# A change to a kernel

A Trainium2 kernel in raw Bass. Each change is traced through the code before it is run; then its result is given, and at the end why.

## The inputs

From the reference program:

~~~python
D_MODEL = 1024
BATCH = 1
SEQ = 1024
DEPTH = 1
DEC_BATCH = 8
DEC_SEQ = 4
PAST_LEN = 8192
PAGE_SIZE = 128
HEAD_DIM = 64
N_ATT_HEADS = 8
N_KV_HEADS = 2
KV_GROUP = N_ATT_HEADS // N_KV_HEADS
WINDOW = 128
ATT_BLOCK = WINDOW
N_RET_HEADS = 4
RET_QK_DIM = 64
RET_V_DIM = 128
RET_CHUNK = 128
N_MEM = 256
N_X_HEADS = 4
X_HEAD_DIM = D_MODEL // N_X_HEADS
X_WIDTH = N_X_HEADS * X_HEAD_DIM
D_FF = 4 * D_MODEL
RMS_EPS = 1e-6
GN_EPS = 1e-5
ATT_Q_W = N_ATT_HEADS * HEAD_DIM
ATT_KV_W = N_KV_HEADS * HEAD_DIM
RET_QK_W = N_RET_HEADS * RET_QK_DIM
RET_V_W = N_RET_HEADS * RET_V_DIM
MIX_OUT = ATT_Q_W + RET_V_W
IN_SIZES = (ATT_Q_W, ATT_KV_W, ATT_KV_W, RET_QK_W, RET_QK_W, RET_V_W, RET_V_W)
D_IN = sum(IN_SIZES)
kernel_name = "hymba_swa_sink_retention_step"
F32 = jnp.float32
_drawn_inputs = setup_inputs
def setup_inputs(seed: int = 0) -> dict:
    key = jax.random.key(seed)
    ks = jax.random.split(key, 32)
    def nrm(k, shape, scale):
        return jax.random.normal(k, shape, F32) * scale
    d = DEPTH
    return {
        'x_prompt': nrm(ks[0], (BATCH, SEQ, D_MODEL), 1.0),
        'x_sample': nrm(ks[1], (DEC_BATCH, DEC_SEQ, D_MODEL), 1.0),
        'mem_prompt': nrm(ks[2], (BATCH, N_MEM, D_MODEL), 1.0),
        'cache_win_k': nrm(ks[3], (d, DEC_BATCH, WINDOW, N_KV_HEADS, HEAD_DIM), 1.0),
        'cache_win_v': nrm(ks[4], (d, DEC_BATCH, WINDOW, N_KV_HEADS, HEAD_DIM), 1.0),
        'state_ret': nrm(ks[5], (d, DEC_BATCH, N_RET_HEADS, RET_QK_DIM, RET_V_DIM), 1.0),
        'cache_mem_k': nrm(ks[6], (d, DEC_BATCH, N_MEM, N_X_HEADS, X_HEAD_DIM), 1.0),
        'cache_mem_v': nrm(ks[7], (d, DEC_BATCH, N_MEM, N_X_HEADS, X_HEAD_DIM), 1.0),
        'g_mix': 1.0 + nrm(ks[8], (d, D_MODEL), 0.05),
        'w_in': nrm(ks[9], (d, D_MODEL, D_IN), D_MODEL ** -0.5),
        'attn_sinks': nrm(ks[10], (d, N_ATT_HEADS), 1.0),
        'ret_gn_g': 1.0 + nrm(ks[11], (d, N_RET_HEADS, RET_V_DIM), 0.05),
        'ret_gn_b': nrm(ks[12], (d, N_RET_HEADS, RET_V_DIM), 0.02),
        'w_out': nrm(ks[13], (d, MIX_OUT, D_MODEL), MIX_OUT ** -0.5),
        'g_xattn': 1.0 + nrm(ks[14], (d, D_MODEL), 0.05),
        'g_mem': 1.0 + nrm(ks[15], (d, D_MODEL), 0.05),
        'w_xq': nrm(ks[16], (d, D_MODEL, X_WIDTH), D_MODEL ** -0.5),
        'w_xk': nrm(ks[17], (d, D_MODEL, X_WIDTH), D_MODEL ** -0.5),
        'w_xv': nrm(ks[18], (d, D_MODEL, X_WIDTH), D_MODEL ** -0.5),
        'w_xo': nrm(ks[19], (d, X_WIDTH, D_MODEL), X_WIDTH ** -0.5),
        'g_mlp': 1.0 + nrm(ks[20], (d, D_MODEL), 0.05),
        'w_up': nrm(ks[21], (d, D_MODEL, D_FF), D_MODEL ** -0.5),
        'w_down': nrm(ks[22], (d, D_FF, D_MODEL), D_FF ** -0.5),
        'g_final': 1.0 + nrm(ks[23], (D_MODEL,), 0.05),
    }
def setup_inputs(seed=0):
    import zlib
    import numpy as np
    out = dict(_drawn_inputs(seed))
    spreads = {}
    factors = {'ret_gn_b': 6.893, 'g_xattn': 8.0}
    for name, (base, spread) in spreads.items():
        noise = np.random.default_rng([zlib.crc32(name.encode()), seed]).standard_normal(out[name].shape)
        drawn = base * np.exp(spread * noise) if base else spread * noise
        out[name] = jnp.asarray(drawn.astype(out[name].dtype))
    for name, factor in factors.items():
        out[name] = (out[name] * factor).astype(out[name].dtype)
    return out
~~~

## The kernel

This version passes the check below. Parts that the changes do not touch are left out, as marked.

~~~python
from contextlib import ExitStack
import numpy as np
import concourse.bass as bass
from concourse import mybir
from concourse.alu_op_type import AluOpType as ALU
ACT = mybir.ActivationFunctionType
AX = mybir.AxisListType
F32 = mybir.dt.float32
F32R = mybir.dt.float32r
ds = bass.ds
P = 128
D = 1024
# ... lines 13 to 17 left out
T = TP + TS
NCH = 3
# ... lines 20 to 23 left out
RH, RQ, RV = 4, 64, 128
# ... lines 25 to 27 left out
FC = 4
# ... lines 29 to 43 left out
PHASES = 2 * FC - 1
# ... lines 45 to 48 left out
N_ALL = PHASES * N_JOB
# ... lines 50 to 119 left out
        before = self.n
# ... lines 121 to 129 left out
def layer(nc, io):
    with ExitStack() as ctx:
# ... lines 132 to 221 left out
        xn, _ = place("xn", [P, KB, T], at=at_x)
        tops, _ = place("tops", [P, 2, 2, KH, HT], F32R, at=at_xl)
        ch, _ = place("ch", [P, KB, T], at=at_y)
# ... lines 225 to 270 left out
        def split_lo(dve, u, q):
            dve.wait_ge(s_whi, u + 1)
            dve.tensor_tensor(wlo[:, q], raw_of(u, q), whi[:, q].bitcast(F32), ALU.subtract).then_inc(s_wlo, 1)
        def product(pe, u, q, c, hi, lo, w, before=None, bank=None, count=1, last_block=None, halfway=None, ready=None):
# ... lines 275 to 296 left out
        def unit(pe, u, q, hi, lo, before=None, chunks=range(NCH), ready=None):
# ... lines 298 to 340 left out
        s_xn, XN_FROM = s_krz, NQ
        s_thi, s_tlo, T_FROM = s_hi, s_lo, KB + 2
        s_tadd, TADD_FROM = s_rst, NQ
        s_jhi, s_jlo, J_FROM = s_fhi, s_flo, 7 * KB
        s_hadd, HADD_FROM = s_rg, RH * NCH
# ... lines 346 to 354 left out
        s_relu, s_h = S("mlp_relu"), S("mlp_hidden")
# ... lines 356 to 426 left out
        def split_count(ph, i, g):
            return T_FROM + 2 * (7 * ph + i) + g + 1
        def added_count(ph, i, g):
            return TADD_FROM + 8 * ph + 2 * (i - 2) + g + 1
        def hidden_count(f, i, p):
            return 16 * f + {1: 0, 4: 4, 5: 8, 6: 12}[i] + p + 1
        def quarter(t, k, h, g=None):
            a, n = (KH * k, KH) if g is None else (KH * k + 2 * g, 2)
            return t[:, a:a + n, h * HT:(h + 1) * HT]
        def operand(ph, i, g):
            if i in (0, 1, 6):
                return quarter(ch if ph % 2 else xn, int(i > 0), int(i == 6), g)
            if ph % 2:
                return quarter(ch, int(i == 4), int(i != 4), g)
            return tt[:, 2 * g:2 * g + 2, :]
# ... lines 442 to 469 left out
        def split_at(j):
            ph, r = divmod(j, N_JOB)
            if r not in SPLIT_AT or ph >= PHASES:
                return None
            i, g = SPLIT_AT[r]
            if i == 7:
                return (ph + 1, 0, g) if ph + 1 < PHASES else None
            return ph, i, g
        @block.sync
        def _(sp):
# ... lines 480 to 490 left out
            def first_unit(u):
# ... lines 492 to 495 left out
                elif f in ("mk", "mv"):
# ... lines 497 to 543 left out
            for ph in range(1, PHASES):
# ... lines 545 to 553 left out
            sp.wait_ge(s_tlo, split_count(PHASES - 1, 5, 1))
# ... lines 555 to 570 left out
        def _(pool):
            st = Steps(pool, s_pool)
            def squares(m, parts):
                for n, (a, b, done) in enumerate(parts):
# ... lines 575 to 578 left out
                    else:
# ... lines 580 to 582 left out
                        last = pool.tensor_tensor(ss[:, a:b], ss[:, a:b], sq[:, 0:b - a], ALU.add)
# ... lines 584 to 618 left out
            for n in range(1, NQ):
                pool.wait_ge(s_vt, n + 1)
                wait(pool, s_wo, 2 * n - 2)
                pool.tensor_tensor(vstep[:, n % 2, :], vtok[:, n % 4, :], vtok[:, (n - 1) % 4, :], ALU.subtract).then_inc(s_vstep, 1)
# ... lines 623 to 676 left out
            pool.dma_start(sst[:].rearrange("p b j e -> p (b j) e"), state_rows(io["state_ret"])).then_inc(s_sst, 16)
            ret_root(5)
            gated(0, range(3))
            ret_root(6)
            gated(0, (3,))
            pool.wait_ge(S("smp_var"), 1)
            pool.tensor_tensor(grs_s, gvar_s, mhalf[:, 0:1], ALU.pow).then_inc(S("smp_rstd"), 1)
            gated(1, range(3))
            ret_root(7)
            gated(1, (3,))
            gated(2, range(RH))
            pool.wait_ge(S("smp_affine"), 4)
            pool.tensor_tensor(smz[:, 10:14, :], rfs[:], za[:, 6:10, TP:T], ALU.mult).then_inc(S("smp_gated"), 1)
            pool.wait_ge(s_rstate, RH * NQ)
            for e in range(2):
                pool.dma_start(io["p_ret"][0, 0].rearrange("(j h) d e -> h d j e", h=2)[e], state[e * RQ:(e + 1) * RQ, :, e, :]).then_inc(s_pret, 16)
            pool.wait_ge(s_flo, PIECES + 3 * KB)
            for k in range(4, KB):
                pool.dma_start(hT[:, k, :], spill[k]).then_inc(s_back[1], 16)
            pool.wait_ge(S("smp_state"), 2)
            pool.dma_start(state_rows(io["s_ret"]), sst[:].rearrange("p b j e -> p (b j) e")).then_inc(S("smp_state_stored"), 16)
            def residual_squares(u0, before, last_chunk=False):
                def body(u):
                    for q in range(2):
                        if not (isinstance(u, int) and u == u0 and q == 0):
                            pool.wait_ge(s_ss, before + (u - u0) + q)
                        m = u - u0 + q
                        if isinstance(u, int) and u == U_OUT:
                            squares(m, halves((s_ev, O_BEFORE + 5 + q)))
                        elif last_chunk:
                            squares(m, [(2 * CW, T, (s_ev, chunks_before(u + q + 1)))])
                        else:
                            squares(m, halves((s_ev, chunks_before(u + q + 1))))
                body(u0)
                st.loop(1, 3, lambda i: body(i * 2 + u0))
                if u0 < U_END - 8:
                    body(u0 + 6)
                    return
                for i in range(2 * NCH):
                    pool.wait_ge(s_ss, before + 6 + i)
                    squares(6 + i % 2, [(i // 2 * CW, (i // 2 + 1) * CW, (s_ev, E_BEFORE + i + 1))])
            residual_squares(U_OUT, 0)
            pool.wait_ge(s_mm, chunks_before(U_XQ))
            pool.wait_ge(s_mout, 48)
            pool.dma_start(mkT[:].rearrange("p k t -> p (k t)"), mkT_d).then_inc(s_xld, 16)
            pool.dma_start(mv[:], io["p_mem_v"].rearrange("l b (t p) h d -> p (l b t) (h d)", p=P)).then_inc(s_xld, 16)
            pool.wait_ge(s_ev, chunks_before(U_XO))
            pool.tensor_copy(xqs[:], xq[:, :, TP:T]).then_inc(S("sx_q_kept"), 1)
            pool.wait_ge(S("sx_q_kept"), 1)
            def xo_squares(m):
                u = U_XO + m
                pool.wait_ge(s_ss, KB + m)
                squares(m, [(0, CW, (s_ev, chunks_before(u) + 2)), (CW, 2 * CW, (s_ev, chunks_before(u) + 3))])
            pool.wait_ge(s_xol, 10)
            for b in range(2):
                sx_load(pool, b, "cache_mem_k", 2 * b, lambda slot: s_kl[slot])
            pool.wait_ge(s_xol, 12)
            pool.wait_ge(s_xs, XSC)
            for b in range(2):
                sx_load(pool, b, "cache_mem_v", values_at(b), lambda slot: s_kl[slot])
            pool.wait_ge(s_xpT, XSC)
            pool.memset(qxm[:], 0.0).then_inc(S("sx_q_kept"), 1)
            pool.wait_ge(S("sx_q_kept"), 2)
            for t in range(DT):
                pool.tensor_copy(own_columns(qxm, t), xqs[:, :, t:TS:DT]).then_inc(S("sx_q_kept"), 1)
            pool.wait_ge(s_xo, 2 * XH)
            pool.memset(pxm[:], 0.0).then_inc(S("sx_p_cleared"), 1)
            for b in range(2, NB):
                pool.wait_ge(s_kT, 2 * b - 2)
                sx_load(pool, b, "cache_mem_k", b % 2 * 2, lambda slot: s_kl[slot])
                if b in (4, 6):
                    xo_squares(b // 2 - 2)
            for b in range(2, 4):
                pool.wait_ge(s_kT, 2 * (NB - 3 + b))
                sx_load(pool, b, "cache_mem_v", values_at(b), lambda slot: s_kl[slot])
            for m in range(2, KB):
                xo_squares(m)
            residual_squares(U_XB, 2 * KB, last_chunk=True)
            def w_sum(ph, i, p):
                j = {2: 0, 3: 2, 5: 4, 6: 3}[i]
# ... lines 757 to 791 stand in the diff
                    if ph % 2 and 14 <= r < 18:
                        p = r - 14
                        pool.wait_ge(s_jev, evacuated(ph, 3, p))
                        pool.tensor_tensor(hT[:, KH + p, 0:HT], hT[:, KH + p, 0:HT], vsum[p][:], ALU.add).then_inc(s_hadd, 1)
                    if ph % 2 and 18 <= r < 22:
                        p = r - 18
                        pool.tensor_tensor(hT[:, KH + p, HT:T], hT[:, KH + p, HT:T], vsum[p][:], ALU.add).then_inc(s_hadd, 1)
                    if ph % 2 and 22 <= r < 26:
                        p = r - 22
                        pool.wait_ge(s_jev, evacuated(ph, 5, p))
                        pool.tensor_tensor(hT[:, p, HT:T], hT[:, p, HT:T], usum[:, p, :], ALU.subtract).then_inc(s_hadd, 1)
            residual_squares(U_END - 8, 3 * KB)
        @block.scalar
        def _(act):
            def copy(out, in_):
                return act.activation(out, in_, ACT.Copy)
            def prep_hi(m, dst, g, done):
                act.wait_ge(*done)
                act.activation(row(dst, m), row(hT, m), ACT.Copy, scale=gains[:, g, ds(m, 1)]).then_inc(s_hi, 1)
            def root(n):
                act.wait_ge(s_ev, chunks_before({2: U_OUT, 3: U_XO}[n]))
                for c in range(NCH):
                    act.wait_ge(s_nmm, 3 * (n - 1) + c + 1)
                    act.activation(rstd[:, c * CW:(c + 1) * CW], ps[:, 2 + c, 0:CW], ACT.Sqrt, scale=1.0 / D, bias=small[:, 4:5]).then_inc(s_root, 1)
            def ahead(u, q):
                split_hi(act, u + q + 1, 1 - q)
            with nc.allow_non_contiguous_dma(reason="a vector of 1024 onto the partitions"):
                act.dma_start(gains[:, G_MIX, :], io["g_mix"][0].rearrange("(k p) -> p k", p=P)).then_inc(s_first, 16)
            def x_keep(t):
                w = P if t < NQ else TS
                act.wait_ge(s_xT, t + 1)
                copy(hT[:, 0:4, t * P:t * P + w], ps[:, 2 + 2 * (t % 2), :].rearrange("p (k t) -> p k t", k=4)[:, :, 0:w]).then_inc(s_xea, 1)
            def first_hi(g):
                for k in range(KB):
                    act.wait_ge(s_xea if k < 4 else s_xed, min(3 * g + 3, XT))
                    act.activation(xhi[:, k, group(g)], hT[:, k, group(g)], ACT.Copy, scale=gains[:, G_MIX, k:k + 1]).then_inc(s_fhi, 1)
            def square(n, w, in_):
                wait(act, s_sqx, n)
                act.activation(ss[0:w, 0:D], in_, ACT.Square, accum_out=sqx[0:w, n:n + 1]).then_inc(s_sqx, 1)
            def square_x(t):
                w = P if t < NQ else TS
                square(t, w, xin[0:w, t, :])
            def rstd_x(g):
                act.wait_ge(s_nmm, g + 1)
                w = group(g).stop - group(g).start
                copy(rstd[:, group(g)], ps[:, SPREAD[g], 0:w]).then_inc(s_rstd, 1)
            act.wait_ge(S("dve_constants"), 3)
            copy(small[:, 5:6], small[:, 4:5]).then_inc(S("dve_constants"), 1)
            act.wait_ge(s_first, 32)
            for t in range(3):
                x_keep(t)
            split_hi(act, 0, 0)
            first_hi(0)
            square_x(0)
            x_keep(3)
            split_hi(act, 1, 1)
            square_x(1)
            square_x(2)
            x_keep(4)
            x_keep(5)
            first_hi(1)
            x_keep(6)
            rstd_x(0)
            square_x(3)
            square_x(4)
            x_keep(7)
            x_keep(8)
            square_x(5)
            first_hi(2)
            split_hi(act, 2, 0)
            rstd_x(1)
            for t in range(6, XT):
                square_x(t)
            act.wait_ge(s_tab, 16 * N_TABS)
            square(XT, P, memx[:, 0, :])
            rstd_x(2)
            square(XT + 1, P, memx[:, 1, :])
            split_hi(act, U_MK, 1)
            act.wait_ge(s_xT, XT + 1)
            for k in range(KB):
# ... lines 872 to 1102 left out
            def operand_hi(ph, i, g):
# ... lines 1104 to 1106 left out
                if i in (2, 3, 4, 5):
                    act.wait_ge(s_tadd, added_count(ph, i, g))
                elif ph == 0 and i < 2:
                    act.wait_ge(s_xn, XN_FROM + KH * i + 2 * g + 2)
                elif ph % 2:
                    act.wait_ge(s_h, hidden_count(ph // 2, {0: 1, 1: 4, 6: 5}[i], 2 * g + 1))
                copy(split_of(ph, i, 0)[:, 2 * g:2 * g + 2, :], operand(ph, i, g)).then_inc(s_thi, 1)
# ... lines 1114 to 1118 left out
            def hidden(f, i, p, src, kept=None):
                k, h = {1: (0, 0), 4: (1, 0), 5: (1, 1), 6: (0, 1)}[i]
                done = act.activation(cell(ch, k, h, p), src, ACT.Relu)
                done.then_inc(s_relu if kept is None else kept, 1)
                if kept is None:
                    act.wait_ge(s_relu, hidden_count(f, i, p) - KH * (f + 1))
                else:
                    act.wait_ge(kept, C11_FROM + KH * f + p + 1)
                act.activation(cell(ch, k, h, p), cell(ch, k, h, p), ACT.Square).then_inc(s_h, 1)
            def hidden_of(j):
                ph, r = divmod(j, N_JOB)
                i, p = JOBS[r]
                if ph % 2 == 0 and i in (4, 5, 6):
                    k, h = {4: (1, 0), 5: (1, 1), 6: (0, 1)}[i]
                    act.wait_ge(s_jev, evacuated(ph, i, p) - (1 if i == 5 else 0))
                    hidden(ph // 2, i, p, cell(ch, k, h, p))
            def last_hi(i, p):
                k, h = {1: (0, 0), 4: (1, 0), 5: (1, 1), 6: (0, 1)}[i]
                act.wait_ge(s_h, hidden_count(FC - 1, i, p))
                copy(xhi[:, KH * k + p, h * HT:(h + 1) * HT], ch[:, KH * k + p, h * HT:(h + 1) * HT]).then_inc(s_fhh, 1)
# ... lines 1139 to 1152 left out
            for j in range(N_ALL + 1):
                ph, r = divmod(j, N_JOB)
                if j > 0:
                    i, p = JOBS[(j - 1) % N_JOB]
                    f = (j - 1) // N_JOB
                    if i == 0:
                        act.wait_ge(s_job, j)
                        copy(two(usum[:, p, :]) if f % 2 else cell(ch, 0, 1, p), pair_out(p)).then_inc(s_uc, 1)
# ... lines 1161 to 1169 left out
                final = ph >= PHASES - 1 and (r > 24 or ph == PHASES)
                if not final and j > 1:
                    hidden_of(j - 2)
                if ph == PHASES - 1 and 17 <= r < 21:
                    last_hi(1, r - 17)
                if ph == PHASES - 1 and 21 <= r < 25:
                    last_hi(4, r - 21)
                if final:
                    if r == 25:
                        hidden_of(j - 2)
                    p = r - 25 if ph < PHASES else 3
# ... lines 1181 to 1226 left out
        def _(pe):
# ... lines 1228 to 1729 left out
            for j in range(N_ALL):
# ... lines 1731 to 1746 left out
                elif i > 1:
# ... lines 1748 to 1750 left out
                for c in range(2):
                    out = ps[:, PAIR_BANK[p] + c, 0:QT]
                    for k in range(KH):
                        if p == 0 and c == 0 and k % 2 == 0:
                            pe.wait_ge(s_tlo, split_count(ph, i, k // 2))
# ... lines 1756 to 1760 left out
            pe.wait_ge(s_jev, evacuated(PHASES - 1, 6, 1))
# ... lines 1762 to 1799 left out
        def _(dve):
            st = Steps(dve, s_dve)
            def prep_lo(m, n, hi, lo, g):
                dve.wait_ge(s_hi, n + 1)
                dve.scalar_tensor_tensor(row(lo, m), row(hT, m), gains[:, g, ds(m, 1)], row(hi, m).bitcast(F32), ALU.mult, ALU.subtract).then_inc(s_lo, 1)
# ... lines 1805 to 1820 left out
            def added(m0):
                def f(u, q, c):
                    return dve.tensor_tensor(chunk(hT, u - m0, c), ps[:, (q + c) % 2, 0:CW], chunk(hT, u - m0, c), ALU.add)
# ... lines 1824 to 1842 left out
            def first_lo(g, blocks=range(KB)):
                for k in blocks:
# ... lines 1845 to 1849 left out
                    dve.scalar_tensor_tensor(xlo[:, k, group(g)], hT[:, k, group(g)], gains[:, G_MIX, k:k + 1], xhi[:, k, group(g)].bitcast(F32), ALU.mult, ALU.subtract).then_inc(s_flo, 1)
            def mean_squares(n, a, b):
                dve.wait_ge(s_sqx, b)
                dve.tensor_scalar(msx[:, a:b], sqx[:, a:b], 1.0 / D, EPS_N, ALU.mult, ALU.add).then_inc(s_ms, 1)
# ... lines 1854 to 1908 left out
            for k in range(KB):
                dve.wait_ge(s_fhi, 3 * KB + k // 2 * 2 + 2)
                dve.scalar_tensor_tensor(mnlo[:, k, :], ps[:, 2 + k // 2, (k % 2) * NM:(k % 2) * NM + NM], gains[:, G_MEM, k:k + 1], mnhi[:, k, :].bitcast(F32),
                                         ALU.mult, ALU.subtract).then_inc(s_flo, 1)
# ... lines 1913 to 1926 left out
            def softmax_tail(c0, n, probs, exp_sem, exp_n, out_sem, sink=True):
                dve.wait_ge(exp_sem, exp_n)
                if sink:
                    st.did(dve.tensor_tensor(wsum[:, c0:c0 + n], wsum[:, c0:c0 + n], wsink[:, c0:c0 + n], ALU.add))
# ... lines 1931 to 1936 left out
            def win_max(n, half):
# ... lines 1938 to 1940 left out
                for i in range(2):
                    for kv in range(NKV):
                        dve.scalar_tensor_tensor(sc[:, half, kv * 2 + i, seen(n)], dist[:, seen(n)], 8.0 * SLOPES[kv * G + half * 2 + i],
                                                 ps[:, 2 + kv, i * 2 * P + seen(n).start:(i + 1) * 2 * P], ALU.mult, ALU.add).then_inc(s_wsb, 1)
# ... lines 1945 to 1955 left out
                dve.tensor_tensor(low4, sink, top4, ALU.subtract).then_inc(s_wm, 1)
# ... lines 1957 to 1999 left out
            def stats(o_of, gst, gmv, gvar, var_sem, meanwhile=None):
# ... lines 2001 to 2008 left out
                dve.tensor_scalar(gvar, gmv.rearrange("p (h m) -> p h m", m=2)[:, :, 1], EPS_G, None, ALU.add).then_inc(var_sem, 1)
            def normed(o_of, onrm, gmv, grs, out_sem):
                for h in range(RH):
                    dve.tensor_scalar(onrm[:, h, :], o_of(h), gmv[:, 2 * h:2 * h + 1], grs[:, h:h + 1], ALU.subtract, ALU.mult).then_inc(out_sem, 1)
# ... lines 2013 to 2019 left out
            def ret_update(n):
                dve.wait_ge(s_rs, n + 1)
                for h in range(RH):
                    e, j = h % 2, h // 2
                    r = slice(e * RQ, (e + 1) * RQ)
                    dve.scalar_tensor_tensor(state[r, j, e, :], state[r, j, e, :], gl[r, j:j + 1], ps[r, 6, j * RV:(j + 1) * RV], ALU.mult, ALU.add).then_inc(s_rstate, 1)
# ... lines 2026 to 2029 left out
            def mixed_lo(c):
                x = prompt_chunk(c)
                for k in range(KB):
                    dve.wait_ge(s_fhi, PIECES + c * KB + k + 1)
                    dve.tensor_tensor(xlo[:, k, x], mixed_row(k)[:, x], xhi[:, k, x].bitcast(F32), ALU.subtract).then_inc(s_flo, 1)
# ... lines 2035 to 2037 left out
            def sample_max():
# ... lines 2039 to 2041 left out
                st.did(dve.tensor_reduce(wrec[:, 4:6], wdif.rearrange("p (k g) -> p k g", g=G), AX.X, ALU.add))
                dve.wait_ge(S("smp_scores"), 1)
                dve.tensor_tensor(ssc[:], ps[:, 2:4, 0:160], stable("bias").rearrange("p (k c) -> p k c", k=NKV), ALU.add).then_inc(S("smp_s_ready"), 1)
# ... lines 2045 to 2052 left out
                dve.tensor_tensor(wdif[:, 0:2], wrec[:, 4:6], wmax[:, 0:2], ALU.subtract).then_inc(S("smp_max"), 1)
# ... lines 2054 to 2056 left out
            for n in range(NQ):
# ... lines 2058 to 2070 left out
                if n == 6:
# ... lines 2072 to 2076 left out
                    dve.tensor_scalar(gvar_s, gmv_s[:, 1:2], EPS_G, None, ALU.add).then_inc(S("smp_var"), 1)
# ... lines 2078 to 2094 left out
                if n == 6:
                    dve.wait_ge(S("smp_rstd"), 1)
                    dve.tensor_scalar(ons[:], os_[:], gmv_s[:, 0:1], grs_s, ALU.subtract, ALU.mult).then_inc(S("smp_normed"), 1)
# ... lines 2098 to 2102 left out
            def out_evacuate(q, c):
                dve.wait_ge(s_mm, O_BEFORE + 2 * c + q + 1)
                dve.tensor_tensor(hT[:, q, c * CW:(c + 1) * CW], ps[:, q, 0:CW], hT[:, q, c * CW:(c + 1) * CW], ALU.add).then_inc(s_ev, 1)
# ... lines 2106 to 2112 left out
            for i, m in ((0, 0), (4, 10)):
                dve.wait_ge(S("smp_hi"), i // 4 + 1)
                dve.tensor_tensor(xlo[:, i:i + 4, TP:T], smz[:, m:m + 4, :], xhi[:, i:i + 4, TP:T].bitcast(F32), ALU.subtract).then_inc(S("smp_lo"), 1)
# ... lines 2116 to 2124 left out
            for j in range(2):
                dve.scalar_tensor_tensor(sst[:, :, j, :], sst[:, :, j, :], stable("gl")[:, j:j + 1], bank(2, 4).rearrange("p (b j e) -> p b j e", b=NB, j=2)[:, :, j, :],
                                         ALU.mult, ALU.add).then_inc(S("smp_state"), 1)
# ... lines 2128 to 2139 left out
            def last_row_lo(c):
                x = slice(c * CW, (c + 1) * CW)
                dve.wait_ge(s_hi, KB + c)
                dve.scalar_tensor_tensor(ylo[:, KB - 1, x], hT[:, KB - 1, x], gains[:, G_X, KB - 1:KB], yhi[:, KB - 1, x].bitcast(F32), ALU.mult, ALU.subtract).then_inc(s_lo, 1)
# ... lines 2144 to 2162 left out
            def cross_lo(j, d):
                k = j // 2 * 2 + d
                dve.wait_ge(s_xoh, XRES - 4 + j % 2 * 2 + d + 1)
                dve.tensor_tensor(ylo[:, k, cross_half(j)], ps[:, cross_bank(j, d), :], yhi[:, k, cross_half(j)].bitcast(F32), ALU.subtract).then_inc(s_xol, 1)
            def kept_lo(k):
                dve.wait_ge(s_xoh, (6, 7, 8, 9, 11, 12)[k])
                dve.tensor_tensor(ylo[:, k, 0:TP], xq[:, k, 0:TP], yhi[:, k, 0:TP].bitcast(F32), ALU.subtract).then_inc(s_xol, 1)
            for h in range(XH - 1):
                u, j = U_XQ + 2 + 2 * h, 4 * h
                split_lo(dve, u + 1, 1)
                evacuate(u, 0, 0, scaled(xq, U_XQ))
                cross_max(j)
                cross_max(j + 1)
                cross_probs(j)
                cross_probs(j + 1)
                evacuate(u, 0, 1, scaled(xq, U_XQ))
                cross_max(j + 2)
                cross_probs(j + 2)
                cross_max(j + 3)
                cross_probs(j + 3)
                evacuate(u, 0, 2, scaled(xq, U_XQ))
                split_lo(dve, u + 2, 0)
                cross_keep(2 * h)
                evacuate(u + 1, 1, 0, scaled(xq, U_XQ))
                evacuate(u + 1, 1, 1, scaled(xq, U_XQ))
                if h < XH - 2:
                    cross_keep(2 * h + 1)
                evacuate(u + 1, 1, 2, scaled(xq, U_XQ))
            kept_lo(0)
            kept_lo(1)
            cross_keep(5)
            cross_max(12)
            kept_lo(2)
            cross_probs(12)
            cross_max(13)
            kept_lo(3)
            cross_probs(13)
            cross_max(14)
            cross_probs(14)
            cross_max(15)
            cross_probs(15)
            kept_lo(4)
            kept_lo(5)
            for j in (6, 7):
                for d in range(2):
                    cross_lo(j, d)
            def xo_evacuate(u, c):
                dve.wait_ge(s_mm, chunks_before(u) + 2 + c)
                dve.tensor_tensor(chunk(hT, u - U_XO, c), ps[:, c, 0:CW], chunk(hT, u - U_XO, c), ALU.add).then_inc(s_ev, 2 - c)
            def sx_keys(i):
                for r in range(2):
                    for kb in range(2):
                        t = i * 4 + (2 * r + kb)
                        dve.wait_ge(s_kT, t + 1)
                        wait(dve, s_ksc, t - kb)
                        dve.tensor_copy(kxT[:, 4:8, kb * P:(kb + 1) * P], ps[:, 3 + 2 * kb, :].rearrange("p (k t) -> p k t", k=4)).then_inc(s_ked, 1)
                    xo_evacuate(i + U_XO, r)
                    if r == 0:
                        split_lo(dve, i + U_XO + 1, (i + 1) % 2)
            for i in range(NB // 2):
                sx_keys(i)
            dve.wait_ge(s_ksc, 2 * NB)
            st.did(dve.tensor_reduce(wmax[:, 0:1], ps[:, 6, 0:NM], AX.X, ALU.max))
            st.settle()
            dve.tensor_scalar(wneg[:, 0:1], wmax[:, 0:1], -1.0 / 16, None, ALU.mult).then_inc(S("sx_max"), 1)
            softmax_tail(0, 1, lambda h: sxp[:], S("sx_exp"), 1, S("sx_probs"), sink=False)
            for c in range(2):
                xo_evacuate(U_XO + 4, c)
            for i in range(NB // 2 - 1):
                split_lo(dve, i + U_XO + 5, (i + 1) % 2)
                xo_evacuate(i + U_XO + 5, 0)
                if i < NB // 2 - 2:
                    xo_evacuate(i + U_XO + 5, 1)
            split_lo(dve, U_XB, 0)
            dve.wait_ge(s_xoh, XRES + 1)
            dve.tensor_tensor(ylo[:, :, TP:T].rearrange("p (h a) t -> p a h t", a=2), ps[:, 3, 0:KB * TS].rearrange("p (a h t) -> p a h t", a=2, t=TS),
                              yhi[:, :, TP:T].bitcast(F32).rearrange("p (h a) t -> p a h t", a=2), ALU.subtract).then_inc(s_xol, 1)
            xo_evacuate(U_XO + 7, 1)
            def x_normed(k, a, b):
                dve.scalar_tensor_tensor(xn[:, k, a:b], hT[:, k, a:b], gains[:, G_MLP, k:k + 1], rstd[:, a:b], ALU.mult, ALU.mult).then_inc(s_xn, 1)
            def operand_lo(ph, i, g):
# ... lines 2244 to 2249 stand in the diff
            def into(dst, x, y, op):
                dve.tensor_tensor(dst, x, y, op).then_inc(s_jev, 1)
            def job_evacuate(j):
                ph, r = divmod(j, N_JOB)
                i, p = JOBS[r]
                out = pair_out(p)
                if evac_count(ph, i):
                    dve.wait_ge(s_job, j + 1)
                if ph % 2 == 0:
                    c12, c21, c22 = cell(ch, 0, 1, p), cell(ch, 1, 0, p), cell(ch, 1, 1, p)
                    if i == 2:
                        into(c22, out, c12, ALU.add)
                    if i == 3:
                        into(c22, out, c22, ALU.subtract)
                        into(c12, out, c12, ALU.subtract)
                    if i == 4:
                        into(c21, c22, out, ALU.subtract)
                    if i == 5:
                        into(c22, out, c22, ALU.add)
                        into(c12, out, c12, ALU.add)
                    if i == 6:
                        into(c12, out, c12, ALU.subtract)
                    return
                h11, h12, h21, h22 = (cell(hT, k, h, p) for k in range(2) for h in range(2))
                u, v = two(usum[:, p, :]), two(vsum[p][:])
                adds = HADD_FROM + 12 * (ph // 2)
                if i == 1:
                    into(h11, out, h11, ALU.add)
                if i == 2:
                    into(v, out, u, ALU.add)
                if i == 3:
                    into(v, out, v, ALU.subtract)
                    into(u, out, u, ALU.subtract)
                if i == 4:
                    dve.wait_ge(s_hadd, adds + p + 1)
                    into(h21, h21, out, ALU.subtract)
                if i == 5:
                    into(u, out, u, ALU.add)
                    dve.wait_ge(s_hadd, adds + KH + p + 1)
                    into(h22, out, h22, ALU.add)
                if i == 6:
                    dve.wait_ge(s_hadd, adds + 2 * KH + p + 1)
                    into(h12, out, h12, ALU.add)
            def last_lo(i, p):
                k, h = {1: (0, 0), 4: (1, 0), 5: (1, 1), 6: (0, 1)}[i]
                n = FHH_FROM + LAST_ORDER.index((i, p)) + 1
                dve.wait_ge(s_fhh, n)
                x = slice(h * HT, (h + 1) * HT)
                dve.tensor_tensor(yhi[:, KH * k + p, x], ch[:, KH * k + p, x], xhi[:, KH * k + p, x].bitcast(F32), ALU.subtract).then_inc(s_fhl, 1)
            LAST_ORDER = [(1, p) for p in range(KH)] + [(4, p) for p in range(KH)] + [(i, p) for p in range(KH) for i in (5, 6)]
            for m in range(8):
                if m < 7:
                    split_lo(dve, U_XB + m + 1, 1 - m % 2)
                dve.wait_ge(s_mm, chunks_before(U_XB + m + 1))
                dve.tensor_tensor(hT[:, m, 2 * CW:T], ps[:, m % 2, 0:CW], hT[:, m, 2 * CW:T], ALU.add).then_inc(s_ev, 3)
                if m == 1:
                    invert(3, 0)
                    invert(3, 1)
                if m == 2:
                    for k in range(KH):
                        x_normed(k, 0, 2 * CW)
                if m in (4, 5):
                    operand_lo(0, 0, m - 4)
            weight_lo(0)
            weight_lo(1)
            for k in range(KH, KB):
                x_normed(k, 0, 2 * CW)
            weight_lo(2)
            for j in range(N_ALL + 1):
# ... lines 2319 to 2324 stand in the diff
                    invert(3, 2)
                    for k in (0, 1, 4, 5, 2, 3, 6, 7):
                        x_normed(k, 2 * CW, T)
                if j + 3 < N_ALL:
                    weight_lo(j + 3)
                if ph == PHASES - 1 and 17 <= r < 21:
                    last_lo(1, r - 17)
                if ph == PHASES - 1 and 21 <= r < 25:
                    last_lo(4, r - 21)
                if ph == PHASES - 1 and r >= 25:
                    last_lo(5, r - 25)
                    last_lo(6, r - 25)
                    if r == 26:
                        split_lo(dve, U_D, 0)
            last_lo(5, 3)
            last_lo(6, 3)
            run(U_D, 8, added(U_D), last=True)
            split_lo(dve, U_END - 1, 1)
            def last_evacuate(q, c):
                x = slice(c * CW, (c + 1) * CW)
                dve.wait_ge(s_mm, E_BEFORE + 2 * c + q + 1)
                dve.tensor_tensor(hT[:, KB - 2 + q, x], ps[:, q, 0:CW], hT[:, KB - 2 + q, x], ALU.add).then_inc(s_ev, 1)
            def y_rms(n, a, b, w=P):
                dve.wait_ge(s_root, 6 + n + 1)
                dve.reciprocal(tok_rms[0:w, a:b], tok_rms[0:w, a:b]).then_inc(s_rstd, 1)
            def y_keep(t):
                dve.wait_ge(s_yt, t + 1)
                dve.wait_ge(s_rstd, 9 + (1, 2, 4)[y_group(t)])
                w = P if t < NQ else TS
                dve.tensor_scalar(ytok[:, t, 512:D] if t < NQ else ystok[:, 512:D], ps[0:w, 3 + 2 * (t % 2), :], tok_rms[0:w, t:t + 1], None, ALU.mult).then_inc(s_yed, 1)
            last_evacuate(0, 0)
            last_evacuate(1, 0)
            last_evacuate(0, 1)
            last_evacuate(1, 1)
            y_rms(0, 0, 2)
            y_keep(0)
            y_keep(1)
            last_evacuate(0, 2)
            y_rms(1, 2, 5)
            y_keep(2)
            y_keep(3)
            last_evacuate(1, 2)
            y_keep(4)
            y_rms(2, 5, NQ)
            y_rms(3, NQ, XT, TS)
            for t in range(5, XT):
                y_keep(t)
_INS = ["x_prompt", "x_sample", "mem_prompt", "cache_win_k", "cache_win_v", "state_ret", "cache_mem_k", "cache_mem_v", "g_mix", "w_in",
        "attn_sinks", "ret_gn_g", "ret_gn_b", "w_out", "g_xattn", "g_mem", "w_xq", "w_xk", "w_xv", "w_xo", "g_mlp", "w_up", "w_down", "g_final"]
_OUTS = [("y_prompt", (1, TP, D)), ("y_sample", (NB, DT, D)), ("p_win_k", (1, 1, WIN, NKV, HD)), ("p_win_v", (1, 1, WIN, NKV, HD)),
         ("p_ret", (1, 1, RH, RQ, RV)), ("p_mem_k", (1, 1, NM, XH, D // XH)), ("p_mem_v", (1, 1, NM, XH, D // XH)),
         ("s_win_k", (1, NB, WIN, NKV, HD)), ("s_win_v", (1, NB, WIN, NKV, HD)), ("s_ret", (1, NB, RH, RQ, RV))]
def kernel(**inputs):
    import concourse.bacc as bacc
    from concourse.bass_utils import run_bass_kernel_spmd
    nc = bacc.Bacc("TRN2", target_bir_lowering=False, num_devices=1)
    arrays, io = {}, {}
    given = {name: np.ascontiguousarray(inputs[name]) for name in _INS}
    given["tables"], given["sample_tables"] = tables()
    for name, a in given.items():
        arrays[f"in_{name}"] = a
        io[name] = nc.dram_tensor(f"in_{name}", a.shape, mybir.dt.from_np(a.dtype), kind="ExternalInput").ap()
    for name, shape in _OUTS:
        io[name] = nc.dram_tensor(f"out_{name}", shape, F32, kind="ExternalOutput").ap()
    layer(nc, io)
    r = run_bass_kernel_spmd(nc, [arrays], core_ids=[0])
    return tuple(r.results[0][f"out_{name}"] for name, _ in _OUTS)
~~~

## The check

Each version is built for the chip and then run in the instruction-level simulator with its race detector on. The run must end, and the outputs must be finite and agree with the reference within bounds. A version can fail by a data race, a semaphore race, a deadlock, NaN or inf, wrong values, a read of memory that it has not written, or a refusal by the build. The simulator fills memory that was never written with NaN and refuses most reads of bytes that still belong to an earlier tile.

## Change 1, to the kernel above

~~~diff
--- before.py
+++ after.py
@@ -757,35 +757,8 @@
                 pool.wait_ge(s_jlo, J_FROM + job_at(ph, j, p) + 1)
                 m, k = {2: (KH + p, 0), 3: (KH + p, 1), 5: (KH + p, 0), 6: (p, 1)}[i]
                 pool.dma_start(w_slot(i, p), w_from(ph, m, k), accum_op=ALU.add).then_inc(w_ready(ph, i, p)[0], 16)
-            def x_sum(ph, i, g):
-                up = ph % 2 == 0
-                b = xn if up else ch
-                if i == 2:
-                    if ph == 0:
-                        pool.wait_ge(s_xn, XN_FROM + (12, 16)[g])
-                    if up and ph:
-                        pool.wait_ge(s_hadd, HADD_FROM + 12 * (ph // 2))
-                    if not up:
-                        pool.wait_ge(s_h, hidden_count(ph // 2, 6, 2 * g + 1))
-                    x, y, op = quarter(b, 1, 1, g), quarter(b, 0, 1, g), ALU.subtract
-                elif i == 3:
-                    pool.wait_ge(s_tlo, split_count(ph, 2, g))
-                    x, y, op = operand(ph, 2, g), quarter(b, 0, 0, g), ALU.add
-                elif i == 4:
-                    pool.wait_ge(s_tlo, split_count(ph, 3, g))
-                    x, y, op = operand(ph, 3, g), quarter(b, 1, 0, g), ALU.subtract
-                elif up:
-                    pool.wait_ge(s_tlo, split_count(ph, 4, g))
-                    x, y, op = quarter(b, 0, 1, g), quarter(b, 0, 0, g), ALU.subtract
-                else:
-                    pool.wait_ge(s_tadd, added_count(ph, 4, g))
-                    x, y, op = quarter(b, 1, 1, g), operand(ph, 3, g), ALU.subtract
-                pool.tensor_tensor(operand(ph, i, g), x, y, op).then_inc(s_tadd, 1)
-            SUM_AT = {1: (2, 0), 2: (2, 1), 7: (3, 0), 8: (3, 1), 11: (4, 0), 12: (4, 1), 15: (5, 0), 16: (5, 1)}
             for ph in range(PHASES):
                 for r in range(N_JOB):
-                    if r in SUM_AT:
-                        x_sum(ph, *SUM_AT[r])
                     for i, r0 in ((2, 0), (3, 6), (6, 10), (5, 14)):
                         if r0 <= r < r0 + KH:
                             w_sum(ph, i, r - r0)
@@ -2244,6 +2217,31 @@
                 dve.wait_ge(s_thi, split_count(ph, i, g))
                 b = slice(2 * g, 2 * g + 2)
                 dve.tensor_tensor(split_of(ph, i, 1)[:, b, :], operand(ph, i, g), split_of(ph, i, 0)[:, b, :].bitcast(F32), ALU.subtract).then_inc(s_tlo, 1)
+            def x_sum(ph, i, g):
+                up = ph % 2 == 0
+                b = xn if up else ch
+                if i == 2:
+                    if ph == 0:
+                        dve.wait_ge(s_xn, XN_FROM + (12, 16)[g])
+                    if up and ph:
+                        dve.wait_ge(s_hadd, HADD_FROM + 12 * (ph // 2))
+                    if not up:
+                        dve.wait_ge(s_h, hidden_count(ph // 2, 6, 2 * g + 1))
+                    x, y, op = quarter(b, 1, 1, g), quarter(b, 0, 1, g), ALU.subtract
+                elif i == 3:
+                    dve.wait_ge(s_tlo, split_count(ph, 2, g))
+                    x, y, op = operand(ph, 2, g), quarter(b, 0, 0, g), ALU.add
+                elif i == 4:
+                    dve.wait_ge(s_tlo, split_count(ph, 3, g))
+                    x, y, op = operand(ph, 3, g), quarter(b, 1, 0, g), ALU.subtract
+                elif up:
+                    dve.wait_ge(s_tlo, split_count(ph, 4, g))
+                    x, y, op = quarter(b, 0, 1, g), quarter(b, 0, 0, g), ALU.subtract
+                else:
+                    dve.wait_ge(s_tadd, added_count(ph, 4, g))
+                    x, y, op = quarter(b, 1, 1, g), operand(ph, 3, g), ALU.subtract
+                dve.tensor_tensor(operand(ph, i, g), x, y, op).then_inc(s_tadd, 1)
+            SUM_AT = {2: (2, 0), 3: (2, 1), 7: (3, 0), 8: (3, 1), 11: (4, 0), 12: (4, 1), 15: (5, 0), 16: (5, 1)}
             def weight_lo(j):
                 dve.wait_ge(s_jhi, J_FROM + j + 1)
                 dve.tensor_tensor(w_split(wlo, j), w_slot(*JOBS[j % N_JOB]), w_split(whi, j).bitcast(F32), ALU.subtract).then_inc(s_jlo, 1)
@@ -2319,6 +2317,8 @@
                 ph, r = divmod(j, N_JOB)
                 if j > 0:
                     job_evacuate(j - 1)
+                if r in SUM_AT and ph < PHASES:
+                    x_sum(ph, *SUM_AT[r])
                 if split_at(j) is not None:
                     operand_lo(*split_at(j))
                 if j == 3:
~~~

### Trace

1. The diff, in order.
 a. Pool queue: `x_sum` is removed. It wrote `operand(ph, i, g)` and incremented `s_tadd`, after waits on `s_xn`, `s_hadd`, `s_h`, `s_tlo` or `s_tadd`.
 b. Pool queue: the old `SUM_AT` table is removed, with slots 1, 2, 7, 8, 11, 12, 15, 16, and so is its call in the `for ph` / `for r` loop. `w_sum` and the `hT` additions stay.
 c. Vector queue: the same `x_sum` body is added with `dve` in place of `pool`, and a `SUM_AT` whose first two slots are now 2 and 3.
 d. Vector queue: the call `x_sum(ph, *SUM_AT[r])` is added in `for j in range(N_ALL + 1)`, after `job_evacuate(j - 1)` and before `operand_lo`, the `if j == 3:` block and `weight_lo(j + 3)`.

2. Operands in the new place. The inputs are `xn`, `ch` or `operand(...)`, which is `tt` or a quarter of `ch`. The Pool instruction took the same tensors, and the Trainium skill (PSUM) says that GpSimd cannot access PSUM, so all of them are in SBUF. VectorE may read two SBUF inputs. Shapes come from `quarter`: two blocks by `HT` columns, all partitions, for output and inputs alike. Every operand spans the partitions from the same start, so no input pair starts in different quadrants. Legality closes here.

3. The removed Pool waits. Does any remaining Pool instruction lean on them? `w_sum` keeps `pool.wait_ge(s_jlo, J_FROM + job_at(ph, j, p) + 1)` ahead of its accumulating DMA. The additions at r 14 to 17 keep `pool.wait_ge(s_jev, evacuated(ph, 3, p))`, and those at 22 to 25 keep the wait for job 5. Those at 18 to 21 have no wait of their own and add `vsum[p]`, whose last write is the job 3 evacuation that r 14 to 17 already waited for. These bodies run only where `ph % 2` is 1. The even-phase slots hold only `w_sum`, so no `hT` write moves ahead in phase 0.

4. The count on `s_xn` in phase 0. `s_xn, XN_FROM = s_krz, NQ` shares a semaphore with an earlier use that leaves it at `NQ`. Each `x_normed` adds 1. Its calls are as follows.
 - At m == 2 of the `U_XB` loop: `for k in range(KH): x_normed(k, 0, 2 * CW)`. `operand` and `quarter` put two pairs of blocks in each half, so KH is 4 and this adds 4, giving NQ + 4.
 - After that loop: `for k in range(KH, KB): x_normed(k, 0, 2 * CW)`. KB is 8 by `D` over `P`, so this adds 4, giving NQ + 8.
 - Inside the job loop under `if j == 3:`: eight calls in the order 0, 1, 4, 5, 2, 3, 6, 7 on columns `2 * CW` to `T`, going from NQ + 9 to NQ + 16.
 The reader side agrees. `operand_hi` in phase 0 waits for `XN_FROM + KH * i + 2 * g + 2`, which is 2, 4, 6 and 8 past the base, satisfied by the first eight. The sum waits for `(12, 16)[g]`, meaning the tails of blocks 0, 1, 4, 5 and then all of them.

5. The Vector job loop, first trips, with ph = 0.
 - j = 0: `r in SUM_AT` is false; `weight_lo(3)` follows.
 - j = 1: `job_evacuate(0)`; slot 1 is no longer in the table; `weight_lo(4)`.
 - j = 2: `job_evacuate(1)`, then `SUM_AT[2]` is (2, 0). `x_sum(0, 2, 0)` takes `if i == 2` and `if ph == 0`, and emits `dve.wait_ge(s_xn, XN_FROM + (12, 16)[g])` with g = 0. It requires NQ + 12.
 - j = 3: this would emit `job_evacuate(2)`, `x_sum(0, 2, 1)` with a wait for NQ + 16, and only afterwards the eight `x_normed` calls.
 At j = 2 the counter can hold at most NQ + 8.

6. Can another queue supply the missing four? The only printed `then_inc(s_xn, 1)` stands in `x_normed`, which is a `dve` instruction. Other increments reach the same object under the name `s_krz` in omitted lines. The base `NQ` fixes their total: had they given more, `operand_hi`'s waits at XN_FROM + 2 to + 8 would pass before the blocks were normalised. So the four increments come only from instructions behind the wait on the same Vector queue. The Trainium skill (PSUM) states that the VectorE queue is strict FIFO, and a wait on it holds all that follows. Nothing at j = 3 can go ahead, so the queue waits for itself.

7. Why did the Pool form end? On Pool the wait for NQ + 12 held only Pool while Vector walked on to j = 3 and raised the count. Could Vector have been held earlier by Pool's product? The second operand split comes from `operand_lo`, after `s_thi`, which ScalarE raises after `s_tadd`; its slot is in `SPLIT_AT`, which is left out. That does not affect the self-wait, because the count is produced strictly later in program order.

8. Later phases, briefly. The `up and ph` branch waits for `s_hadd`, which Pool raises in the odd phase before. The odd branch waits for `s_h` from ScalarE after job 6, whose last evacuation Vector issues at r = 0 of the new phase, ahead of slot 2. For i = 3 the wait on `s_tlo` reaches `split_count(ph, 2, g)`, and its producer `operand_lo` sits at an unprinted slot. No judgement is possible there, and phase 0 comes first.

9. Does anything fail ahead of j = 2? No new access has been executed by then. The Pool weight sums in phase 0 still wait on `s_jlo`, so losing the earlier Pool waits does not let a weight slot be overwritten before its low part is formed. Vector stops, jobs later lack their evacuations and splits, TensorE waits on `s_jlo`, and the run cannot end. The cause holds on every schedule.

10. Weighing: the certain fault is the `s_xn` wait for NQ + 12 placed ahead of its own producers on the same in-order queue. No race or value fault is met before it. The forecast is a deadlock at job 2 of phase 0.

Verdict before the run: it deadlocks (chance of passing: 2 in 100).

### Result

The version deadlocked.

~~~text
DeadlockException: Deadlock detected!
simulate(): machine quiescent with 53 timeline(s) still parked — deadlock:
  core 0 I-1093: parked on SemWait { wait: SyncWait { sync_type: semaphore, id: 118, ant_name: Some("piece_lo"), wait_mode: sem_ge_imm, wait_value: Some(65), wait_reg: None }, receive_overhead_ns: 8 }
  core 0 I-16273: parked on SemWait { wait: SyncWait { sync_type: semaphore, id: 153, ant_name: Some("ret_kz"), wait_mode: sem_ge_imm, wait_value: Some(20), wait_reg: None }, receive_overhead_ns: 7 }
  core 0 I-2385: parked on SemWait { wait: SyncWait { sync_type: semaphore, id: 151, ant_name: Some("ret_q_scaled"), wait_mode: sem_ge_imm, wait_value: Some(9), wait_reg: None }, receive_overhead_ns: 8 }
[cut]
~~~

## Trying a fix

Steps 5 and 6 found this fault. The cut message parks `I-16273` on `ret_kz` for 20: `s_xn` is `s_krz`, and `XN_FROM + 12` is 20 with `NQ` 8. The phase 0 sums must follow the eight `x_normed` calls; moving these calls earlier would also move `invert`.

~~~diff
--- before.py
+++ after.py
@@ -2318,5 +2318,5 @@
                 if j > 0:
                     job_evacuate(j - 1)
-                if r in SUM_AT and ph < PHASES:
+                if j > 3 and r in SUM_AT and ph < PHASES:
                     x_sum(ph, *SUM_AT[r])
                 if split_at(j) is not None:
@@ -2326,4 +2326,6 @@
                     for k in (0, 1, 4, 5, 2, 3, 6, 7):
                         x_normed(k, 2 * CW, T)
+                    for g in range(2):
+                        x_sum(0, 2, g)
                 if j + 3 < N_ALL:
                     weight_lo(j + 3)
~~~

Both sums now follow all sixteen increments, and `j > 3` removes only their two early calls, so `s_tadd` keeps its count and order. The passing kernel could not have split operand 2 before this block, since its Pool sums needed the same counts. The main risk is the unprinted `SPLIT_AT`: the sums at 7, 8, 11, 12, 15 and 16 need the preceding operand split in an earlier Vector trip. Those slots probably allow it. Chance of passing: 77 in 100.

The patched version passed the check.

The run confirms the order: both phase 0 sums complete behind the sixteen `s_xn` increments, and the other slots complete as placed. It says nothing of a chip, where the patched version was not run. The patch cures the fault and gives up only the early place of those two sums. The forecast guessed at `SPLIT_AT`; for 15 and 16 in odd phases, `dve.wait_ge(s_tadd, added_count(ph, 4, g))` needs Vector's own sum, not a split.

## Why change 1 failed

The deciding rule comes from the Trainium skill (PSUM): the VectorE queue is strict FIFO, so a wait on it cannot be met by increments that stand behind it on that queue. In the kernel before the change the same wait stood on Pool, so Vector could go on to j = 3. A chip would therefore hang on the same wait; not run.

The trace in hindsight. The forecast was right. Steps 4 to 6 decided it, and they hold. Step 6 inferred the total of the earlier increments from `XN_FROM = NQ`, because the `s_krz` increments are left out; the printed wait value 20 agrees with that base for NQ = 8, and the park shows that the count had not reached 20. Step 7 left the slots of `SPLIT_AT` open, and step 8 left the `s_tlo` producer for i = 3 open. The stop in phase 0 did not settle those. The patched version keeps the call ahead of `operand_lo`, with slots 7, 8, 11, 12, 15 and 16 in every phase and slots 2 and 3 in the later phases, and it runs to the end. So the splits that those sums wait for are issued in time, and those slots hid no second deadlock behind the first.

To carry over. When an instruction with a semaphore wait moves to another engine's queue, count the increments which that queue itself issues before the new place; any that the wait needs and that stand later in the same in-order queue make it wait for itself.
